# A change to a kernel

A Trainium2 kernel in Tile. Each change is traced through the code before it is run; then its result is given, and at the end why.

## The inputs

From the reference program:

~~~python
D_MODEL = 1024
BATCH = 1
SEQ = 512
DEPTH = 1
SSD_EXPAND = 2
D_INNER = SSD_EXPAND * D_MODEL
SSD_HEAD_DIM = 64
SSD_HEADS = D_INNER // SSD_HEAD_DIM
SSD_GROUPS = 4
SSD_HEADS_PER_GROUP = SSD_HEADS // SSD_GROUPS
D_STATE = 128
D_CONV = 5
SSD_CHUNK = 128
CONV_DIM = D_INNER + 2 * SSD_GROUPS * D_STATE
NORM_EPS = 1e-5
ATTN_HEAD_DIM = 64
DIL_PATTERNS = ((128, 1), (512, 4), (2048, 16))
N_PATTERNS = len(DIL_PATTERNS)
HEADS_PER_PATTERN = 4
ATTN_HEADS = N_PATTERNS * HEADS_PER_PATTERN
ATTN_WIDTH = ATTN_HEADS * ATTN_HEAD_DIM
ATTN_OUT_WIDTH = HEADS_PER_PATTERN * ATTN_HEAD_DIM
D_FF = 4 * D_MODEL
N_BRANCHES = 2
IN_SPLITS = (D_INNER, CONV_DIM, SSD_HEADS, SSD_HEADS, ATTN_WIDTH, ATTN_WIDTH, ATTN_WIDTH, N_BRANCHES * D_MODEL)
IN_COLS = sum(IN_SPLITS)
kernel_name = "hybrid_ssd_dilated_attn_gated_deepnorm"
_drawn_inputs = setup_inputs
def setup_inputs(seed: int = 0) -> dict:
    key = jax.random.key(seed)
    ks = jax.random.split(key, 24)
    beta = (8.0 * DEPTH) ** -0.25
    nrm = lambda k, shape: jax.random.normal(k, shape, dtype=jnp.float32)
    def dt_bias(k):
        dt = jnp.exp(jax.random.uniform(k, (SSD_HEADS,), minval=math.log(1e-3), maxval=math.log(1e-1)))
        return dt + jnp.log(-jnp.expm1(-dt))
    return {
        "x": nrm(ks[0], (BATCH, SEQ, D_MODEL)),
        "w_in": nrm(ks[1], (D_MODEL, IN_COLS)) * D_MODEL ** -0.5,
        "b_gate": 0.02 * nrm(ks[2], (N_BRANCHES * D_MODEL,)),
        "conv_w": nrm(ks[3], (D_CONV, CONV_DIM)) * D_CONV ** -0.5,
        "conv_b": 0.02 * nrm(ks[4], (CONV_DIM,)),
        "dt_bias_f": dt_bias(ks[5]),
        "dt_bias_b": dt_bias(ks[6]),
        "a_log_f": jnp.log(jax.random.uniform(ks[7], (SSD_HEADS,), minval=1.0, maxval=16.0)),
        "a_log_b": jnp.log(jax.random.uniform(ks[8], (SSD_HEADS,), minval=1.0, maxval=16.0)),
        "d_skip": 1.0 + 0.1 * nrm(ks[9], (SSD_HEADS,)),
        "ssd_norm_w": 1.0 + 0.1 * nrm(ks[10], (D_INNER,)),
        "w_proj_ssd": nrm(ks[11], (D_INNER, D_MODEL)) * D_INNER ** -0.5 * beta,
        "w_proj_attn": nrm(ks[12], (ATTN_OUT_WIDTH, D_MODEL)) * ATTN_OUT_WIDTH ** -0.5 * beta,
        "w_out": nrm(ks[13], (D_MODEL, D_MODEL)) * D_MODEL ** -0.5 * beta,
        "ln1_g": 1.0 + 0.1 * nrm(ks[14], (D_MODEL,)),
        "ln1_b": 0.02 * nrm(ks[15], (D_MODEL,)),
        "w_up": nrm(ks[16], (D_MODEL, D_FF)) * D_MODEL ** -0.5 * beta,
        "w_down": nrm(ks[17], (D_FF, D_MODEL)) * D_FF ** -0.5 * beta,
        "ln2_g": 1.0 + 0.1 * nrm(ks[18], (D_MODEL,)),
        "ln2_b": 0.02 * nrm(ks[19], (D_MODEL,)),
    }
def setup_inputs(seed=0):
    import zlib
    import numpy as np
    out = dict(_drawn_inputs(seed))
    spreads = {}
    factors = {'b_gate': 8.0,
     'conv_b': 8.0,
     'd_skip': 6.31,
     'ssd_norm_w': 3.61,
     'ln1_b': 2.86,
     'ln2_b': 2.859}
    for name, (base, spread) in spreads.items():
        noise = np.random.default_rng([zlib.crc32(name.encode()), seed]).standard_normal(out[name].shape)
        drawn = base * np.exp(spread * noise) if base else spread * noise
        out[name] = __import__('jax').numpy.asarray(drawn.astype(out[name].dtype))
    for name, factor in factors.items():
        out[name] = (out[name] * factor).astype(out[name].dtype)
    return out
~~~

## The kernel

This version passes the check below. Parts that the changes do not touch are left out, as marked.

~~~python
import math
from contextlib import ExitStack
import numpy as np
import concourse.bass as bass
import concourse.tile as tile
from concourse import mybir
from concourse._compat import with_exitstack
F32 = mybir.dt.float32
F32R = mybir.dt.float32r
AF = mybir.ActivationFunctionType
ALU = mybir.AluOpType
AX = mybir.AxisListType
P = 128
S = 512
D = 1024
KT = D // P
NCH = S // P
# ... lines 18 to 29 left out
PRIO = 100
TAIL = 4
VC = 416
QT = 1.36
QUOTA = [4, 4, 5, 15]
V_CW, V_CB, V_BG, V_DSK, V_NW = 0, 120, 144, 160, 176
def f32(ap):
    return ap.bitcast(F32)
@with_exitstack
def hybrid_layer_kernel(ctx: ExitStack, tc: tile.TileContext, t: dict, out: bass.AP):
    nc = tc.nc
    act, dve, pool, pe, dma = nc.scalar, nc.vector, nc.gpsimd, nc.tensor, nc.sync
    const = ctx.enter_context(tc.tile_pool(name="const", bufs=1))
    wp = ctx.enter_context(tc.tile_pool(name="wp", bufs=2))
    dram = ctx.enter_context(tc.tile_pool(name="dram", bufs=1, space=bass.MemoryType.DRAM))
    ident = const.tile([P, P], F32, name="ident")
# ... lines 46 to 48 left out
    dr_acr = dram.tile([64, S], F32, name="dr_acr")
    dr_ear = dram.tile([64, S], F32, name="dr_ear")
    dr_qk = dram.tile([12, P, S], F32, name="dr_qk")
    dr_v = dram.tile([S, 768], F32, name="dr_v")
    dr_gate = dram.tile([16, P, S], F32, name="dr_gate")
    dr_st = dram.tile([S, 8], F32, name="dr_st")
    dr_w0 = dram.tile([S, 4], F32, name="dr_w0")
    fillers = [("q", j) for j in range(6)] + [("k", j) for j in range(6)] + [("g", j) for j in range(16)]
    def col_tile(kind, j):
        base = {"z": 0, "x": 16, "B": 32, "C": 36, "q": 40, "k": 46, "g": 52}[kind]
        return t["w_in"][base + j]
    class Stream:
        def __init__(self):
            self.srcs, self.raw, self.hl, self.n, self.end = [], {}, {}, 0, None
        def add(self, ap, width=1024, hold=None):
            self.srcs.append((ap, width, hold))
        def load(self, i):
            if i < len(self.srcs) and i not in self.raw and (self.end is None or i < self.end):
                ap, width, hold = self.srcs[i]
                r = wp.tile([P, 1024], F32, name=f"wraw{i}", tag="wraw", bufs=3)
                self.raw[i] = r
# ... lines 70 to 76 stand in the diff
            if i < len(self.srcs) and i not in self.hl and (self.end is None or i < self.end):
                self.load(i)
                ap, width, hold = self.srcs[i]
                if hold and hold[0] not in held:
                    return
                r = self.raw[i]
                if hold:
                    h = held[hold[0]].tile([P, 1024], F32R, name=f"wh{i}", tag=f"h{hold[1]}", bufs=1)
                    l = held[hold[0]].tile([P, 1024], F32R, name=f"wl{i}", tag=f"l{hold[1]}", bufs=1)
                else:
# ... lines 87 to 104 stand in the diff
            self.prep(i)
            for j in range(i, i + 4):
                self.load(j)
            for j in range(i + 1, i + 1 + ahead):
                self.prep(j)
# ... lines 110 to 115 stand in the diff
        hl = [(sl(wh, k), rl) for k, (rh, rl) in enumerate(rs)]
        lh = [(sl(wl, k), rh) for k, (rh, rl) in enumerate(rs)]
        a, b = (hl, lh) if late == "w" else (lh, hl)
        seq = [p for pair in zip(hh, a) for p in pair] + b
        for n, (l, r) in enumerate(seq):
            ins = pe.matmul(ps, l, r, start=(first and n == 0), stop=(last and n == len(seq) - 1))
            if n % 6 == 5 and n < len(seq) - 1:
                last_mm[0] = ins
                yield QT
        last_mm[0] = ins
    def mm3(ps, ls, rs, first=True, last=True, check=True):
        n = len(ls)
        for i, ((lh, ll), (rh, rl)) in enumerate(zip(ls, rs)):
            pe.matmul(ps, lh, rh, start=(first and i == 0), stop=False, skip_group_check=not check)
            pe.matmul(ps, lh, rl, start=False, stop=False, skip_group_check=not check)
            ins = pe.matmul(ps, ll, rh, start=False, stop=(last and i == n - 1), skip_group_check=not check)
        return ins
    edge = ctx.enter_context(tc.tile_pool(name="edge", bufs=1, side="right"))
    edge.tile([P, 56], F32, name="edge")
    vq_ctx = ExitStack()
    vq = vq_ctx.enter_context(tc.tile_pool(name="vq", bufs=1, side="right"))
    ps_ctx = ExitStack()
    psp = ps_ctx.enter_context(tc.tile_pool(name="psp", bufs=2, space=bass.MemoryType.PSUM))
    def ps_tile(tag, name, bufs):
        return psp.tile([P, 512], F32, name=name, tag=tag, bufs=bufs)
    pa = ExitStack()
    cp = pa.enter_context(tc.tile_pool(name="cp", bufs=1))
    tri = cp.tile([P, 5, P], F32, name="tri")
    vec = cp.tile([P, 192], F32, name="vec")
    dtv = cp.tile([P, P], F32, name="dtv", tag="dtv", bufs=1)
    t_le, t_ge, t_gt, t_lt, ones = (tri[:, i, :] for i in range(5))
    xp = pa.enter_context(tc.tile_pool(name="xp", bufs=1))
    se = pa.enter_context(tc.tile_pool(name="se", bufs=2))
    class Work:
        late = None
        def tile(self, shape, dt, name, tag, bufs):
            home = se if tag in ("sq", "x", "acc", "B", "C") else self.late
            return home.tile(shape, dt, name=name, tag=tag, bufs=bufs)
    sp = Work()
    plan0 = [("B", 0), ("C", 0)] + [("x", j) for j in range(4)]
    mix = []
    nf = 0
    for g in range(GROUPS):
        conv = [] if g == 3 else [("B", g + 1), ("C", g + 1)] + [("x", 4 * g + 4 + j) for j in range(4)]
        light = [] if g else [("z", j) for j in range(4)]
        nz = [] if g == 3 else [("z", 4 * g + 4 + j) for j in range(4)]
        fl = fillers[nf:nf + QUOTA[g]]
        nf += QUOTA[g]
        while nz or fl:
            light += fl[:1] + nz[:1]
            fl, nz = fl[1:], nz[1:]
        seq, na, nb = [], len(light), len(conv)
        while light or conv:
            if light and (not conv or (na - len(light)) * (nb + 1) <= (nb - len(conv) + 1) * (na - 1)):
                seq.append(light.pop(0))
            else:
                seq.append(conv.pop(0))
        mix.append(seq)
    for k, j in plan0 + mix[0] + mix[1] + mix[2] + mix[3]:
        ws.add(col_tile(k, j))
    xh = [xp.tile([P, S], F32R, name=f"xh{k}") for k in range(KT)]
    xl = [xp.tile([P, S], F32R, name=f"xl{k}") for k in range(KT)]
    xs_hl = list(zip(xh, xl))
    warm = sp.tile([P, S], mybir.dt.bfloat16, name="warm", tag="sq", bufs=2)
    dve.memset(warm, 0.0)
    ps_w = ps_tile("tp", "ps_warm", 3)
# ... lines 182 to 230 stand in the diff
                for kind, ps, w in two:
                    pe.matmul(ps, w[wx][:, wk], xx[k], start=(k == 0 and n == 0), stop=(k == KT - 1 and n == 2))
        return two
    def v_dt_stage(two):
        LO, HI = slice(0, 256), slice(256, 512)
        a11, a12, a21, a22 = xr[:, 0:4, LO], xr[:, 4:8, LO], xr[:, 0:4, HI], xr[:, 4:8, HI]
# ... lines 237 to 274 stand in the diff
            for q in range(2):
                ps = chain[name][q][:, :VC]
                for k in range(4):
                    if p in straight:
                        k0, q0 = straight[p]
                        ts_ = slice((q0 + q) * P, (q0 + q + 1) * P)
# ... lines 281 to 319 stand in the diff
        dve.scalar_tensor_tensor(e, w1, -1.0, e, op0=ALU.add, op1=ALU.subtract)
        act.activation(w1, w1, AF.Ln)
        act.activation(d1, w1, AF.Exp, scale=-1.0)
        dve.tensor_mul(e, e, d1)
        dve.tensor_sub(w1, w1, e)
        dve.scalar_tensor_tensor(tok[:, :, 0:64], xb, 0.0, w1, op0=ALU.max, op1=ALU.add)
        dve.tensor_mul(tok[:, :, 64:128], tok[:, :, 0:64], na.unsqueeze(1).to_broadcast([P, NCH, 64]))
    def cumsum_stage():
        pc = ps_tile("tp", "ps_cum", 3)
        p4 = pc.rearrange("p (a c m) -> p a c m", a=2, c=NCH)
        af, ab = tok[:, :, 64:96], tok[:, :, 96:128]
        pe.matmul(p4[:, 0, :, 0:32], t_le, af, start=True, stop=True)
        pe.matmul(p4[:, 0, :, 32:64], t_ge, ab, start=True, stop=True)
        pe.matmul(p4[:, 1, :, 0:32], t_gt, af, start=True, stop=True)
        pe.matmul(p4[:, 1, :, 32:64], t_lt, ab, start=True, stop=True)
        act.copy(acr, p4[:, 0])
        act.activation(wdec, p4[:, 1], AF.Exp)
        dve.tensor_mul(wdec, wdec, tok[:, :, 0:64])
        pq = ps_tile("tp", "ps_tot", 3)
        pe.matmul(pq[:, :256].rearrange("p (c m) -> p c m", c=NCH), ones, tok[:, :, 64:128], start=True, stop=True)
        act.activation(etot.rearrange("p c m -> p (c m)"), pq[:, :256], AF.Exp)
        yield
        pr = ps_tile("tp", "ps_row", 3)
        for c in range(NCH):
            pe.transpose(pr[:64, c * P:(c + 1) * P], acr[:, c, :], ident)
        dve.tensor_scalar(acr[:, :, 32:64], acr[:, :, 32:64], -1.0, None, op0=ALU.mult)
        rows = sp.tile([64, S], F32, name="rows", tag="xw", bufs=1)
        act.copy(rows, pr[:64, :])
        dma.dma_start(dr_acr, rows)
        erows = sp.tile([64, S], F32, name="erows", tag="xwh", bufs=2)
        act.activation(erows, pr[:64, :], AF.Exp)
        dma.dma_start(dr_ear, erows)
    fm = {}
    def conv_silu(ps, ci, dst):
        w = lambda k: vec[:, V_CW + ci * 5 + k:V_CW + ci * 5 + k + 1]
        acc = sp.tile([P, S], F32, name=f"acc{ci}", tag="acc", bufs=2)
        act.activation(acc, ps, AF.Identity, bias=vec[:, V_CB + ci:V_CB + ci + 1], scale=w(2))
        for k, (o0, o1, i0, i1) in ((0, (2, S, 0, S - 2)), (1, (1, S, 0, S - 1)), (3, (0, S - 1, 1, S)), (4, (0, S - 2, 2, S))):
            dve.scalar_tensor_tensor(acc[:, o0:o1], ps[:, i0:i1], w(k), acc[:, o0:o1], op0=ALU.mult, op1=ALU.add)
        act.activation(dst, acc, AF.Tanh)
        dve.scalar_tensor_tensor(dst, dst, 1.0, acc, op0=ALU.add, op1=ALU.mult)
    def tile_task(kind, j):
        wh, wl = ws.get()
        ps = ps_tile("mm", f"ps_{kind}{j}", 3)
        yield from quarters(ps, wh, wl, xs_hl)
        evict(kind, j, ps)
        yield QT
    def evict(kind, j, ps):
        if kind == "x":
            dst = sp.tile([P, S], F32, name=f"x{j}", tag="x", bufs=8)
            conv_silu(ps, j, dst)
            fm["x", j] = dst
        elif kind in "BC":
            dst = sp.tile([P, S], F32, name=f"{kind}{j}", tag=kind, bufs=2)
            conv_silu(ps, (16 if kind == "B" else 20) + j, dst)
            fm[kind, j] = dst
        elif kind == "z":
            th = ys[j]
            act.activation(th, ps, AF.Tanh, scale=0.5)
            dve.scalar_tensor_tensor(th, th, 1.0, ps, op0=ALU.add, op1=ALU.mult)
        elif kind == "g":
            st = xp.tile([P, S], F32, name=f"g{j}", tag="stage", bufs=2)
            act.activation(st, ps, AF.Tanh, scale=0.5, bias=vec[:, V_BG + j:V_BG + j + 1])
            dma.dma_start(dr_gate[j], st)
        else:
            st = xp.tile([P, S], F32, name=f"{kind}{j}", tag="stage", bufs=2)
            sc = 0.125 if kind == "q" else 1.0
            if j < 2:
                act.activation(st, ps, AF.Copy, scale=sc)
            else:
                act.activation(st.rearrange("p (r i) -> p i r", r=4), ps.rearrange("p (i r) -> p i r", r=4), AF.Copy, scale=sc)
            dma.dma_start(dr_qk[{"q": 0, "k": 6}[kind] + j], st)
    last_mm = [None]
    def bg(seq):
        for k, j in seq:
            yield from tile_task(k, j)
    ch = lambda c: slice(c * P, (c + 1) * P)
# ... lines 397 to 400 left out
    def square_split(g):
        sqh = sp.tile([P, S], F32R, name=f"sqh{g}", tag="xw", bufs=1)
        sql = sp.tile([P, S], F32R, name=f"sql{g}", tag="G2", bufs=1)
        act.copy(sqh, tail[g])
        dve.tensor_sub(sql, tail[g], f32(sqh))
        if not onesr:
            onesr.append(cp.tile([P, P], F32R, name="onesr", tag="dtv", bufs=1))
            act.copy(onesr[0], ones)
        sq_hl[g] = sqh, sql
    def norm(g):
        ps = ps_tile("tp", f"ps_ms{g}", 3)
        for i, sq in enumerate(sq_hl.pop(g)):
            pe.matmul(ps, onesr[0], sq, start=(i == 0), stop=(i == 1))
        rr = sp.tile([P, S], F32, name=f"rr{g}", tag="sq", bufs=2)
        act.activation(rr, ps, AF.Ln, bias=epsv[:, 0:1], scale=1.0 / 512.0)
        act.activation(rr, rr, AF.Exp, scale=-0.5)
        for j in range(4 * g, 4 * g + 4):
            dve.scalar_tensor_tensor(ys[j], ys[j], vec[:, V_NW + j:V_NW + j + 1], rr, op0=ALU.mult, op1=ALU.mult)
    def y_out(ys_):
        pys = []
        for n, (g, pr, xt, ms, sqs) in enumerate(ys_):
            py = ps_tile(*(("y", f"ps_y{4 * g + pr}", 2) if n < 2 else ("tp", f"ps_y{4 * g + pr}", 3)))
            for c in range(NCH):
                for hh in range(2):
                    hs = slice((pr * 2 + hh) * HD, (pr * 2 + hh + 1) * HD)
                    pe.matmul(py[hh * HD:(hh + 1) * HD, ch(c)], xt[c][:, hs], ms[hh][:, ch(c)], start=True, stop=True)
            pys.append(py)
        for (g, pr, xt, ms, sqs), py in zip(ys_, pys):
            j = 4 * g + pr
            dve.tensor_add(fm["x", j], fm["x", j], py)
    def gate(ys_):
        for g, pr, xt, ms, sqs in ys_:
            j = 4 * g + pr
            dve.tensor_mul(ys[j], ys[j], fm["x", j])
            sq = sp.tile([P, S], F32, name=f"sq{j}", tag="sq", bufs=2)
# ... lines 436 to 438 left out
            sqs.append(sq)
# ... lines 440 to 449 left out
            be_of[j] = sp.tile([P, 2, S], F32, name=f"be{j}", tag="be", bufs=2)
            for hh in range(2):
                dma.dma_start(be_of[j][hh * HD:(hh + 1) * HD], dr_ear.rearrange("(d h) s -> h d s", d=2)[2 * j + hh:2 * j + hh + 1].to_broadcast([HD, 2, S]))
    def ssd(g):
        xs = [fm["x", 4 * g + j] for j in range(4)]
        B, C = fm["B", g], fm["C", g]
        ps = ps_tile("tp", f"ps_bt{g}", 3)
# ... lines 457 to 462 left out
        ps = ps_tile("tp", f"ps_cb{g}", 3)
# ... lines 464 to 475 left out
        for c0 in range(0, NCH, 2):
# ... lines 477 to 480 left out
            for ps, c in zip(pss, (c0, c0 + 1)):
                xtok = sp.tile([P, S], F32, name=f"xt{g}_{c}", tag="xt", bufs=4)
                act.copy(xtok, ps)
                xt.append(xtok)
            yield 2.0
        bc = lambda ap: ap.unsqueeze(2).to_broadcast([P, 8, HD])
# ... lines 487 to 489 left out
        def weigh(i, d, c):
            hs = slice(d * 32 + g * 8, d * 32 + g * 8 + 8)
            xw = sp.tile([P, S], F32, name=f"xw{g}_{d}_{c}", tag="xw", bufs=1)
            dve.tensor_mul(h3(xw), h3(xt[c]), bc(wdec[:, c, hs]))
            xwh = sp.tile([P, S], F32R, name=f"xwh{g}_{d}_{c}", tag="xwh", bufs=2)
            xwl = sp.tile([P, S], F32R, name=f"xwl{g}_{d}_{c}", tag="xwl", bufs=2)
            ins = act.copy(xwh, xw)
            dve.tensor_sub(xwl, xw, f32(xwh))
            xws.append((xwh, xwl))
            return ins
        weigh(*steps[0])
        ready = late[0]
        for n, (i, d, c) in enumerate(steps):
            hs = slice(d * 32 + g * 8, d * 32 + g * 8 + 8)
            if n < 5:
                ins = weigh(*steps[n + 1])
            yield 3.0
            ps = ps_tile("tp", f"ps_st{g}_{d}_{c}", 3)
            mm3(ps, [(bth[:, ch(c)], btl[:, ch(c)])], [xws[n]])
            nx = c + 1 if d == 0 else c - 1
            pv = sp.tile([P, S], F32, name=f"pv{g}_{d}_{nx}", tag="pv", bufs=6)
            if i == 0:
                act.copy(pv, ps)
            else:
                pool.tensor_mul(h3(pv), h3(prev[d, c]), bc(etot[:, c, hs]))
                with tc.high_priority(PRIO):
# ... lines 516 to 524 left out
        def head(pr, hh):
            h = g * 8 + pr * 2 + hh
            bf, bb = rows_of.pop((h, 0)), rows_of.pop((h, 1))
            U = sp.tile([P, S], F32, name=f"U{h}", tag="U", bufs=2)
            tag, bufs = (("G1", 4), ("G1", 4), ("xwh", 2), ("xwl", 2))[pr]
            G1 = sp.tile([P, S], F32, name=f"G1_{h}", tag=tag, bufs=bufs)
            for c in range(NCH):
                act.activation(U[:, ch(c)], bb[:, ch(c)], AF.Identity, bias=acr[:, c, 32 + h:33 + h])
            for c in range(NCH):
                dve.scalar_tensor_tensor(U[:, ch(c)], bf[:, ch(c)], acr[:, c, h:h + 1], U[:, ch(c)], op0=ALU.subtract, op1=ALU.min)
            load_rows(h + 2)
            act.activation(U, U, AF.Exp)
            for c in range(NCH):
                act.activation(G1[:, ch(c)], cb[0][:, c, :], AF.Copy, scale=tok[:, c, h:h + 1])
            if g == GROUPS - 1:
                for c in range(NCH):
                    dve.scalar_tensor_tensor(G1[:, ch(c)], cb[1][:, c, :], tok[:, c, 32 + h:33 + h], G1[:, ch(c)], op0=ALU.mult, op1=ALU.add)
            else:
                G2 = sp.tile([P, S], F32, name=f"G2_{h}", tag="G2", bufs=1)
                for c in range(NCH):
                    act.activation(G2[:, ch(c)], cb[1][:, c, :], AF.Copy, scale=tok[:, c, 32 + h:33 + h])
# ... lines 546 to 550 left out
        for pr in range(4):
# ... lines 552 to 556 left out
            be = be_of.pop(j)
            load_be(j + 1)
            po = [ps_tile("tp", f"ps_yo{j}_{d}", 3) for d in range(2)]
            for d in range(2):
                for c in range(1 - d, NCH - d):
# ... lines 562 to 566 left out
            dve.scalar_tensor_tensor(xs[pr], xs[pr], vec[:, V_DSK + j:V_DSK + j + 1], be[:, 0, :], op0=ALU.mult, op1=ALU.add)
            ms = []
            with tc.issue_after(ins.ins):
                ms.append(head(pr, 0))
# ... lines 571 to 575 left out
            ms.append(head(pr, 1))
            yield 7.0
            pend.append((g, pr, xt, ms, sqs))
        late[0] = pend
    def run(a, b, ta, tb):
        ua = ub = 0.0
        a, b = iter(a), iter(b)
        la = lb = True
        while la or lb:
            if la and (not lb or ua / ta <= ub / tb):
                try:
                    ua += next(a)
                except StopIteration:
                    la = False
            else:
                try:
                    ub += next(b)
                except StopIteration:
                    lb = False
    with tc.manual_schedule(engines={mybir.EngineType.PE}):
        v_dt_stage(first_tiles())
        vq_ctx.close()
        yp_ctx = ExitStack()
        yp = yp_ctx.enter_context(tc.tile_pool(name="yp", bufs=1, side="right", reuse_waits="tile"))
        ys = [yp.tile([P, S], F32, name=f"y{j}", tag="y", bufs=17) for j in range(16)]
# ... lines 601 to 607 stand in the diff
            rest = len(mix[g]) - (TAIL if g == 3 else 0)
            run(ssd(g), bg(mix[g][:rest]), 86.5 if g else 93.5, 4 * QT * rest)
        y_out(late[0])
        gate(late[0])
        for n, (k, j) in enumerate(mix[3][rest:]):
            for _ in tile_task(k, j):
                pass
            if n == 0:
                square_split(3)
            if n == 1:
                norm(3)
    pa.close()
    a_order = [(d, i) for i in range(2) for d in range(3)] + [(d, i) for d in range(3, 8) for i in range(2)]
    for n, (d, i) in enumerate(a_order):
        if n == 12:
            for q in range(2):
                ws.add(t["w_pa"][q], hold=("wb", q))
        ws.add(t["w_ps"][d, i])
        if n >= 12:
            ws.add(t["w_out"][n - 8], hold=("wo", n - 12))
    for k in range(4):
        ws.add(t["w_out"][k])
        if 0 < k <= NU:
            ws.add(t["w_up"][k - 1], hold=("wu", k - 1))
    mp = ExitStack()
    mx = mp.enter_context(tc.tile_pool(name="mx", bufs=1, reuse_waits="tile"))
# ... lines 634 to 641 left out
    for j in range(16):
        yl.append(yp.tile([P, S], F32R, name=f"yl{j}", tag="y", bufs=17))
        act.copy(yh[j], ys[j])
# ... lines 645 to 649 left out
    def attention():
# ... lines 651 to 656 left out
        def load_qk(n):
            dma.dma_start(qk[n][0], dr_qk[n])
            dma.dma_start(qk[n][1], dr_qk[6 + n])
# ... lines 660 to 666 left out
        b12 = ap.tile([P, 8, P], F32, name="b12")
        ptc = {(gg, jj): ap.tile([P, 4, P], F32, name=f"pt{gg}_{jj}") for gg in range(2) for jj in range(4)}
        tts = [ap.tile([P, 4, P], F32, name=f"tt{n}", tag="tt", bufs=3) for n in range(3)]
        st0 = ap.tile([P, NCH, 2, 4], F32, name="st0")
        stc = ap.tile([P, 2, 2, 4, 4], F32, name="stc")
        nm0 = ap.tile([P, NCH, 4], F32, name="nm0")
# ... lines 673 to 677 left out
        w0 = ap.tile([P, NCH, 4], F32, name="w0")
# ... lines 679 to 681 left out
        dma.dma_start(b0, t["bias0"])
        load_qk(1)
        dma.dma_start(b12, t["bias12"])
        kr = [(max(0, P * b - 64), min(S, P * b + 192)) for b in range(NCH)]
        yield 4.0
        def pair_tiles(n, name):
            tag, bufs = (("tp", 3), ("y", 2))[n]
            return [ps_tile(tag, f"{name}_{hh}", bufs) for hh in range(2)]
        for i in range(2):
            qf, kf = qk[i]
            for bp in range(2):
                pss = pair_tiles(bp, f"ps_s0_{i}{bp}")
                for bb in range(2):
# ... lines 695 to 697 left out
                    for hh in range(2):
                        pr = slice(hh * HD, (hh + 1) * HD)
                        pe.matmul(pss[hh][:, bb * 256 + o:bb * 256 + o + k1 - k0], qf[pr, b * P:(b + 1) * P], kf[pr, k0:k1], start=True, stop=True)
                for hh in range(2):
                    jj = 2 * i + hh
                    for bb in range(2):
# ... lines 704 to 708 left out
                        dve.reduce_max(st0[:, b, 0, jj:jj + 1], pt[:, :w], axis=AX.X)
                        nm = nm0[:, b, jj:jj + 1]
                        dve.tensor_scalar(nm, st0[:, b, 0, jj:jj + 1], -1.0, None, op0=ALU.mult)
                        act.activation(pt[:, :w], pt[:, :w], AF.Exp, bias=nm, accum_out=st0[:, b, 1, jj:jj + 1])
                yield 3.5
        dma.dma_start(vc, dr_v.rearrange("(i r) d -> i r d", r=4)[:, :, 0:512])
        dma.dma_start(v0[:, 1:4, :], dr_v[64:448, 512:768].rearrange("(c p) d -> p c d", p=P))
        dma.dma_start(v0[0:64, 0, :], dr_v[0:64, 512:768])
        dma.dma_start(v0[0:64, 4, :], dr_v[448:512, 512:768])
        dma.dma_start(dr_st.rearrange("(b p) m -> p b m", p=P), st0.rearrange("p b a j -> p b (a j)"))
# ... lines 719 to 837 left out
    def proj_a(d, i):
        wh, wl = ws.get()
        if i == 0:
            ps_a[d] = ps_tile("mm", f"ps_pa{d}", 3)
        ps = ps_a[d]
# ... lines 843 to 848 left out
    def proj_b(d):
        wh, wl = wb[d // 4]
# ... lines 851 to 853 left out
        ps = ps_tile("tp", f"ps_pb{d}", 3)
        mm3(ps, [(wh[:, (o + k) * P:(o + k + 1) * P], wl[:, (o + k) * P:(o + k + 1) * P]) for k in range(2)], list(zip(ath, atl)))
        dve.scalar_tensor_tensor(gb, gb, 1.0, ps, op0=ALU.add, op1=ALU.mult)
        dve.tensor_add(gb, gb, mixa[d])
        mixl.append(mx.tile([P, S], F32R, name=f"mixl{d}", tag="mix", bufs=9))
# ... lines 859 to 870 left out
    held["wb"] = wb_ctx.enter_context(tc.tile_pool(name="wbp", bufs=1, reuse_waits="tile"))
# ... lines 872 to 874 left out
        for _ in proj_a(d, i):
# ... lines 876 to 882 left out
    lp = ctx.enter_context(tc.tile_pool(name="lp", bufs=1, side="right", reuse_waits="tile"))
# ... lines 884 to 890 left out
    hf = hf_ctx.enter_context(tc.tile_pool(name="hf", bufs=1, side="right", reuse_waits="tile")).tile([P, KT, S], F32, name="hf")
# ... lines 892 to 898 left out
    def layer_norm_(r, g, eps, tag):
        st = lp.tile([P, 2, 6], F32, name=f"st{tag}", tag="bst", bufs=2)
# ... lines 901 to 910 left out
    ws.end = len(ws.srcs)
# ... lines 912 to 920 left out
    def out_mm(i, k, wh, wl):
        ts_ = slice(i * P, (i + 1) * P)
        for c in range(2):
            cs = slice(c * 512, (c + 1) * 512)
# ... lines 925 to 936 left out
    def out_tail(i):
# ... lines 938 to 941 left out
        for c in range(2):
            cs = slice(c * 512, (c + 1) * 512)
            dve.scalar_tensor_tensor(h1[i][:, cs], h1[i][:, cs], 2.0 * ALPHA, pso[i][c], op0=ALU.mult, op1=ALU.add)
        layer_norm(h1[i], g1, 0, f"a{i}")
    def h1_transpose(i):
        ts_ = slice(i * P, (i + 1) * P)
# ... lines 948 to 959 left out
        for _ in quarters(ps[:, ts_], wh, wl, [(h[:, ts_], l[:, ts_]) for h, l in ht_hl], "h"):
# ... lines 961 to 974 left out
    fp = ctx.enter_context(tc.tile_pool(name="fp", bufs=1, reuse_waits="tile"))
# ... lines 976 to 991 left out
    LO, HI = slice(0, 256), slice(256, 512)
# ... lines 993 to 1001 left out
    def act_sums():
        a11, a12, a21, a22 = hf[:, 0:4, LO], hf[:, 4:8, LO], hf[:, 0:4, HI], hf[:, 4:8, HI]
# ... lines 1004 to 1018 left out
            raw_w[n, j] = wp.tile([P, 1024], F32, name=f"pr{n}_{j}", tag="wraw", bufs=3)
# ... lines 1020 to 1022 left out
    def slot(name):
# ... lines 1024 to 1027 left out
            return [qp.tile([P, 1024], F32R, name=f"{name}{x}", tag=f"c{x}", bufs=2) for x in "hl"]
        s_ = slot_n[0] % 3
        slot_n[0] += 1
        if s_ < 2:
            return [wp.tile([P, 1024], F32R, name=f"{name}{x}", tag=f"w{x}", bufs=2) for x in "hl"]
        return [fp.tile([P, 1024], F32R, name=f"{name}{x}", tag=f"x{x}", bufs=1) for x in "hl"]
# ... lines 1034 to 1066 left out
    def qmul(ps, a, n, w, first):
        src, k0, cs = mov[a]
# ... lines 1069 to 1083 left out
    def up_seg(n, seg):
# ... lines 1085 to 1108 left out
        elif seg == 2:
            x, _, z, v5, v2 = px[n]
# ... lines 1111 to 1133 left out
    SEQ = [1, 5, 6, 3, 7, 2, 4]
    def acts(ch):
        return r2[ch, 0][:, :, LO], r2[ch, 1][:, :, LO], r2[ch, 0][:, :, HI], r2[ch, 1][:, :, HI]
    def operands(ch, p):
        a11, a12, a21, a22 = acts(ch)
        b11, b12, b21, b22 = [quarter.get((ch, x)) for x in ("B11", "B12", "B21", "B22")]
# ... lines 1140 to 1143 left out
    def sums(ch, p):
        a11, a12, a21, a22 = acts(ch)
        b11, b12, b21, b22 = [quarter.get((ch, x)) for x in ("B11", "B12", "B21", "B22")]
# ... lines 1147 to 1157 left out
        load = {3: "B11", 7: "B12", 2: "B22", 4: "B21"}.get(p)
        if load:
            load_quarter(ch + 1, load)
    def split(ch, p):
        a, w = operands(ch, p)
        ah = fp.tile([P, 4, 256], F32R, name=f"ah{ch}{p}", tag="ah", bufs=2)
        al = fp.tile([P, 4, 256], F32R, name=f"al{ch}{p}", tag="al", bufs=2)
# ... lines 1165 to 1169 left out
            l = qp.tile([P, 1024], F32R, name=f"cl{ch}{p}{j}", tag="cl", bufs=2)
# ... lines 1171 to 1174 left out
    def prepare(ch, n):
# ... lines 1176 to 1179 left out
        ops = split(ch, SEQ[n])
# ... lines 1181 to 1183 left out
    chain = {}
    OUTS = {1: ("X", (0, 0, 1)), 5: ("Z", (1, 1, 1)), 6: ("X", (0, 1, -1)), 3: ("Z", (0, 1, 1)), 7: ("X", (1, 1, -1)), 2: ("Z", (0, 0, 1)), 4: ("X", (1, 0, 1))}
    touched = set()
    def product(ch, p, ops):
        ah, al, wc = ops
        name, (rows, c, sign) = OUTS[p]
        first = p in (1, 5, 2)
        if first:
            chain[name] = [bank(n, f"ps_p{name}{ch}{p}_{n}") for n in BANKS[name]]
        pss = chain[name]
        for j in range(2):
            for q in range(2):
                ts_ = slice(q * P, (q + 1) * P)
                for kk in range(2):
                    ws_ = slice(kk * 512, kk * 512 + 512)
                    k = 2 * j + kk
                    mm3(pss[q], [(ah[:, k, ts_], al[:, k, ts_])], [(wc[j][0][:, ws_], wc[j][1][:, ws_])], first=(first and k == 0), last=(k == 3), check=first)
            if j == 0:
                yield
        op = ALU.add if sign > 0 else ALU.subtract
        for q, ps in enumerate(pss):
            h = h1[rows * 2 + q][:, c * 512:(c + 1) * 512]
            if (rows, c, q) in touched:
                dve.tensor_tensor(h, h, ps, op=op)
            else:
                touched.add((rows, c, q))
                dve.scalar_tensor_tensor(h, h, ALPHA, ps, op0=ALU.mult, op1=op)
# ... lines 1211 to 1223 left out
    with tc.manual_schedule(engines={mybir.EngineType.PE}):
# ... lines 1225 to 1238 left out
        ops = split(0, SEQ[0])
# ... lines 1240 to 1248 left out
    with tc.manual_schedule(engines={mybir.EngineType.PE}):
        for c in range(3):
            for q in range(4):
# ... lines 1252 to 1267 left out
                if q < 3:
                    ops = prepare(c, 2 * q + 1)
                pair_prep(n + 1, 0)
                up_seg(n, 2)
                if q < 3:
                    for _ in product(c, SEQ[2 * q + 1], ops):
                        pass
                    ops = prepare(c, 2 * q + 2)
                else:
# ... lines 1277 to 1282 left out
                    ops = prepare(c, 7)
# ... lines 1284 to 1289 left out
    def split_pair(n):
        i = DN_ORDER[n] - 4
        src = r2[3, i // 2][:, (i % 2) * 2:(i % 2) * 2 + 2, :]
        if n % 2:
            fh = fp.tile([P, 2, S], F32R, name=f"fh{n}", tag="ah", bufs=2)
            fl = fp.tile([P, 2, S], F32R, name=f"fl{n}", tag="al", bufs=2)
        else:
            hl = fp.tile([P, 4, S], F32R, name=f"fhl{n}", tag="r1", bufs=2)
# ... lines 1298 to 1301 left out
    def ln_half(i, c, mv):
        cs = slice(c * 512, (c + 1) * 512)
# ... lines 1304 to 1306 left out
    def down_mm(ps, i, n, w, q, width):
        ts_ = slice(i * P, (i + 1) * P)
# ... lines 1309 to 1338 left out
def _constants():
# ... lines 1340 to 1342 left out
    tri = np.stack([np.eye(P), le, ge, gt, lt, np.ones((P, P))], axis=1).astype(np.float32)
# ... lines 1344 to 1350 left out
    return tri, b0.astype(np.float32), np.concatenate([b1, b2], axis=1).astype(np.float32)
# ... lines 1352 to 1389 left out
~~~

## The check

Each version is built for the chip and then run in the instruction-level simulator with its race detector on. The run must end, and the outputs must be finite and agree with the reference within bounds. A version can fail by a data race, a semaphore race, a deadlock, NaN or inf, wrong values, a read of memory that it has not written, or a refusal by the build. The simulator fills memory that was never written with NaN and refuses most reads of bytes that still belong to an earlier tile. Tile gives a tile its slot at its first write; tiles of one tag take their slots in the order in which the code first writes them, while other ready work may be reordered; a deadlock over slots is found when the kernel is built. The race detector takes semaphore waits and drains, with what follows from them, as order. Queue order serves between TensorE's matmuls and transposes, except in the row-tile case below; on another engine it does not order a compute instruction's write after an earlier compute instruction's read, whatever the distance. It also counts as data races, when nothing orders them, two engines on one PSUM bank and 32-partition quadrant, reads included; two matmuls from different row tiles of one tiling mode into one bank and quadrant; and two Pool instructions in which different Q7 cores both read or both write the same 16 partitions, the cores being counted from each operand's start partition. A wait on an engine's compute instruction covers its earlier compute instructions. Most reads of SBUF or PSUM bytes last written under another tensor's name are refused, padding included.

## Change 1, to the kernel above

~~~diff
--- before.py
+++ after.py
@@ -70,7 +70,7 @@
                 if i > 1:
                     dma.dma_start(r[:, :width], ap)
                 else:
-                    (dma if i else act).dma_start(r[:, :512], ap[:, :512])
+                    act.dma_start(r[:, :512], ap[:, :512])
         def load_rest(self, i):
             dma.dma_start(self.raw[i][:, 512:], self.srcs[i][0][:, 512:])
         def prep(self, i):
@@ -87,18 +87,17 @@
                     h = wp.tile([P, 1024], F32R, name=f"wh{i}", tag="wh", bufs=2)
                     l = wp.tile([P, 1024], F32R, name=f"wl{i}", tag="wl", bufs=2)
                 with tc.high_priority(PRIO):
-                    if i > 1:
-                        act.copy(h[:, :width], r[:, :width])
-                        dve.tensor_sub(l[:, :width], r[:, :width], f32(h[:, :width]))
-                    else:
-                        if i:
-                            act.copy(h[:, :512], r[:, :512])
-                        else:
-                            dve.tensor_copy(h[:, :512], r[:, :512])
-                        self.second = act.copy(h[:, 512:width], r[:, 512:width])
-                        dve.tensor_sub(l[:, :512], r[:, :512], f32(h[:, :512]))
-                        dve.tensor_sub(l[:, 512:width], r[:, 512:width], f32(h[:, 512:width]))
+                    a = act.copy(h[:, :width], r[:, :width])
+                    v = dve.tensor_sub(l[:, :width], r[:, :width], f32(h[:, :width]))
+                if i < 4:
+                    pin("a", a)
+                    pin("v", v)
                 self.hl[i] = (h, l)
+        def halves(self, i):
+            h = wp.tile([P, 1024], F32R, name=f"wh{i}", tag="wh", bufs=2)
+            l = wp.tile([P, 1024], F32R, name=f"wl{i}", tag="wl", bufs=2)
+            self.hl[i] = (h, l)
+            return h, l, self.raw[i]
         def get(self, ahead=1):
             i = self.n
             self.n += 1
@@ -110,6 +109,18 @@
             return self.hl.pop(i)
     held = {}
     ws = Stream()
+    pinned = {}
+    def pin(key, ins):
+        if key in pinned:
+            tc.add_manual_dep(ins.ins, pinned[key], mybir.DependencyInfo(mybir.DependencyClass.NoSync, mybir.DependencyReason.DATA), reason="order")
+        pinned[key] = ins.ins.name
+        return ins
+    def on_act(fn, *args, **kw):
+        with tc.high_priority(PRIO):
+            return pin("a", fn(*args, **kw))
+    def on_dve(fn, *args, **kw):
+        with tc.high_priority(PRIO):
+            return pin("v", fn(*args, **kw))
     def quarters(ps, wh, wl, rs, late="w", first=True, last=True):
         sl = lambda w, k: w[:, k * P:(k + 1) * P]
         hh = [(sl(wh, k), rh) for k, (rh, rl) in enumerate(rs)]
@@ -182,49 +193,56 @@
     for _ in range(WARM):
         pe.matmul(ps_w, warm[:, :P], warm, start=True, stop=True)
     xr = vq.tile([P, KT, S], F32, name="xr")
-    for k in range(KT):
-        if k:
-            dma.dma_start(xr[:, k, :], t["xT"][:, k, :])
-        else:
-            dma.dma_start(xr[:, k, :256], t["xT"][:, k, :256])
-            dma.dma_start(xr[:, k, 256:], t["xT"][:, k, 256:])
-        if k == 0:
-            ws.load(0)
-            ws.load(1)
-        elif k == 3:
+    dma.dma_start(xr[:, 0, :256], t["xT"][:, 0, :256])
+    dma.dma_start(xr[:, 0, 256:], t["xT"][:, 0, 256:])
+    ws.load(0)
+    ws.load(1)
+    for k in range(1, KT):
+        if k == 4:
             ws.load_rest(0)
             ws.load_rest(1)
-    dma.dma_start(vec, t["vec"])
-    dma.dma_start(dtv, t["dtv"].to_broadcast([P, P]))
+        dma.dma_start(xr[:, k, :], t["xT"][:, k, :])
+    ws.load(2)
     wvq = {}
     for i, c in ((0, 0), (0, 1), (1, 1), (1, 0)):
         wvq[i, c] = vq.tile([P, 4, VC], F32, name=f"wv{i}{c}")
         dma.dma_start(wvq[i, c].rearrange("p k n -> p (k n)"), t["w_vd"][i, c])
         if i == c == 0:
-            ws.load(2)
-            dma.dma_start(tri, t["tri"][:, 1:6, :])
-            dma.dma_start(ident, t["tri"][:, 0, :])
-    def split_x(k):
-        if k < KT:
-            with tc.high_priority(PRIO):
-                for cs in ((slice(0, S),) if k else (slice(0, 256), slice(256, S))):
-                    act.copy(xh[k][:, cs], xr[:, k, cs])
-                dve.tensor_sub(xl[k], xr[:, k, :], f32(xh[k]))
-    dve.tensor_scalar(vec[:, V_CW:V_DSK], vec[:, V_CW:V_DSK], 0.5, None, op0=ALU.mult)
+            dma.dma_start(vec, t["vec"])
+    dma.dma_start(dtv, t["dtv"].to_broadcast([P, P]))
+    dma.dma_start(tri, t["tri"][:, 1:6, :])
+    dma.dma_start(ident, t["tri"][:, 0, :])
     tok = cp.tile([P, NCH, P], F32, name="tok")
     acr = cp.tile([P, NCH, 64], F32, name="acr")
     wdec = cp.tile([P, NCH, 64], F32, name="wdec")
     etot = cp.tile([P, NCH, 64], F32, name="etot")
     def first_tiles():
-        split_x(0)
-        ws.prep(0)
-        with tc.issue_after(ws.second.ins):
-            split_x(1)
-        two = []
-        for n, kind in enumerate("BC"):
-            two.append((kind, ps_tile("mm", f"ps_{kind}0", 3), ws.get(0)))
-        for k in range(2, KT):
-            split_x(k)
+        FH, SH = slice(0, 512), slice(512, 1024)
+        bh, bl, br = ws.halves(0)
+        ch_, cl, cr = ws.halves(1)
+        def x_sub(k):
+            on_dve(dve.tensor_sub, xl[k], xr[:, k, :], f32(xh[k]))
+        def low(l, r, h, cs):
+            on_dve(dve.tensor_sub, l[:, cs], r[:, cs], f32(h[:, cs]))
+        for cs in (slice(0, 256), slice(256, S)):
+            on_act(act.copy, xh[0][:, cs], xr[:, 0, cs])
+        on_act(act.copy, ch_[:, FH], cr[:, FH])
+        on_dve(dve.tensor_copy, bh[:, FH], br[:, FH])
+        x_sub(0)
+        low(bl, br, bh, FH)
+        low(cl, cr, ch_, FH)
+        for k in range(1, 4):
+            on_act(act.copy, xh[k], xr[:, k, :])
+            x_sub(k)
+        on_dve(dve.tensor_copy, bh[:, SH], br[:, SH])
+        on_act(act.copy, ch_[:, SH], cr[:, SH])
+        low(bl, br, bh, SH)
+        for k in range(4, KT):
+            on_act(act.copy, xh[k], xr[:, k, :])
+            x_sub(k)
+            if k == 4:
+                low(cl, cr, ch_, SH)
+        two = [(kind, ps_tile("mm", f"ps_{kind}0", 3), ws.get(0)) for kind in "BC"]
         for k in range(KT):
             wk = slice(k * P, (k + 1) * P)
             for n, (wx, xx) in enumerate(((0, xh), (0, xl), (1, xh))):
@@ -237,38 +255,28 @@
         b11, b12, b21, b22 = wvq[0, 0], wvq[0, 1], wvq[1, 0], wvq[1, 1]
         straight = {1: (0, 0), 2: (4, 0), 4: (4, 2)}
         w_of = {1: b11, 5: b11, 6: b11, 3: b22, 7: b12, 2: b21, 4: b11}
-        a_of = {5: a21, 6: a21, 3: a21, 7: a11}
+        a_of = {5: a21, 6: a21, 3: a12, 7: a11}
         outs = {1: ("X", 0, 0, 1.0), 5: ("Z", 1, 1, 1.0), 6: ("X", 0, 1, -1.0), 3: ("Z", 0, 1, 1.0), 7: ("X", 1, 1, -1.0), 2: ("Z", 0, 0, 1.0), 4: ("X", 1, 0, 1.0)}
-        order = [1, 5, 6, 3, 7, 2, 4]
-        chain = {"X": [], "Z": []}
-        xb = vq.tile([P, NCH, 64], F32, name="xb")
-        ops = {}
-        def v_prepare(p):
-            with tc.high_priority(PRIO):
-                h = vq.tile([P, 4, VC], F32R, name=f"vh{p}", tag="vh", bufs=2)
-                l = vq.tile([P, 4, VC], F32R, name=f"vl{p}", tag="vl", bufs=2)
-                sa = None
-                if p in a_of:
-                    sa = vq.tile([P, 2, 4, 256], F32R, name=f"vs{p}", tag="vs", bufs=2)
-                    act.copy(sa[:, 0], a_of[p])
-                    dve.tensor_sub(sa[:, 1], a_of[p], f32(sa[:, 0]))
-                act.copy(h, w_of[p])
-                dve.tensor_sub(l, w_of[p], f32(h))
-                if p == 1:
-                    dve.tensor_sub(a21, a21, a22)
-                    dve.tensor_add(b11, b11, b12)
-                elif p == 5:
-                    dve.tensor_sub(a21, a21, a11)
-                    dve.tensor_add(b11, b11, b22)
-                    pool.dma_start(b12, b22, accum_op=ALU.add)
-                elif p == 6:
-                    dve.scalar_tensor_tensor(a11, a21, -1.0, a22, op0=ALU.mult, op1=ALU.subtract)
-                    dve.tensor_add(a21, a12, a21)
-                    pool.dma_start(b11, b21, accum_op=ALU.add)
-            ops[p] = h, l, sa
-        def v_product(p):
-            h, l, sa = ops.pop(p)
-            name, row, col, sign = outs[p]
+        chain, wops, aops, vo = {}, {}, {}, {}
+        spare = [xr[:, 4 + n, LO].rearrange("p (c m) -> p c m", c=NCH) for n in range(4)]
+        xb = spare[3]
+        def w_high(p):
+            h = vq.tile([P, 4, VC], F32R, name=f"vh{p}", tag="vh", bufs=2)
+            l = vq.tile([P, 4, VC], F32R, name=f"vl{p}", tag="vl", bufs=2)
+            wops[p] = h, l
+            on_act(act.copy, h, w_of[p])
+        def w_low(p):
+            h, l = wops[p]
+            on_dve(dve.tensor_sub, l, w_of[p], f32(h))
+        def a_high(p):
+            sa = aops[p] = vq.tile([P, 2, 4, 256], F32R, name=f"vs{p}", tag="vs", bufs=3)
+            on_act(act.copy, sa[:, 0], a_of[p])
+        def a_low(p):
+            sa = aops[p]
+            on_dve(dve.tensor_sub, sa[:, 1], a_of[p], f32(sa[:, 0]))
+        def product(p):
+            h, l = wops[p]
+            name = outs[p][0]
             first = p in (1, 5, 2)
             if first:
                 chain[name] = [ps_tile(*(("tp", f"ps_v{name}{p}{q}", 3) if name == "X" else ("y", f"ps_v{name}{p}{q}", 2))) for q in range(2)]
@@ -281,39 +289,125 @@
                         ah, al = xh[k0 + k][:, ts_], xl[k0 + k][:, ts_]
                     else:
                         ts_ = slice(q * P, (q + 1) * P)
-                        ah, al = sa[:, 0, k, ts_], sa[:, 1, k, ts_]
+                        ah, al = aops[p][:, 0, k, ts_], aops[p][:, 1, k, ts_]
                     for n, (x_, w_) in enumerate(((ah, h), (al, h), (ah, l))):
                         pe.matmul(ps, x_, w_[:, k, :], start=(first and k == n == 0), stop=(k == 3 and n == 2), skip_group_check=not first)
-                i = row * 2 + q
-                st = vq.tile([P, VC], F32, name=f"vo{p}{q}", tag="vo", bufs=4)
-                act.activation(st, ps, AF.Copy, scale=sign)
-                dst = dr_v[i * P:(i + 1) * P, col * VC:min(768, (col + 1) * VC)]
-                src = st[:, :dst.shape[1]]
-                if p in (3, 7, 2):
-                    pool.dma_start(dst, src, accum_op=ALU.add)
+            vo[p] = vq.tile([P, 2, VC], F32, name=f"vo{p}", tag="vo", bufs=3)
+        def save(p, q):
+            name, row, col, sign = outs[p]
+            on_act(act.activation, vo[p][:, q, :], chain[name][q][:, :VC], AF.Copy, scale=sign)
+            if q:
+                n = min(768, (col + 1) * VC) - col * VC
+                dst = dr_v[row * 256:(row + 1) * 256, col * VC:col * VC + n].rearrange("(q p) n -> p q n", p=P)
+                if p in (6, 7, 2):
+                    pool.dma_start(dst, vo[p][:, :, :n], accum_op=ALU.add)
                 else:
-                    dma.dma_start(dst, src)
-                if col:
-                    if p in (5, 6):
-                        dve.tensor_add(xb[:, i, :], st[:, VC - 64:], dtv[:, 0:64])
-                    else:
-                        dve.tensor_add(xb[:, i, :], st[:, VC - 64:], xb[:, i, :])
-        v_prepare(1)
-        x0 = tile_task("x", 0)
-        next(x0)
-        v_prepare(5)
-        for kind, ps, w in two:
-            evict(kind, 0, ps)
-        for _ in x0:
+                    dma.dma_start(dst, vo[p][:, :, :n])
+        def dt_add(p):
+            row = outs[p][1]
+            part = xb[:, row * 2:row * 2 + 2, :]
+            other = part if p in (6, 7) else dtv[:, 0:64].unsqueeze(1).to_broadcast([P, 2, 64])
+            on_dve(dve.tensor_add, part, vo[p][:, :, VC - 64:], other)
+        def conv_part(kind, ps, ci):
+            dst = sp.tile([P, S], F32, name=f"{kind}0", tag=kind, bufs=8 if kind == "x" else 2)
+            fm[kind, 0] = dst
+            acc = sp.tile([P, S], F32, name=f"acc{ci}", tag="acc", bufs=2)
+            w = lambda k: vec[:, V_CW + ci * 5 + k:V_CW + ci * 5 + k + 1]
+            def start():
+                on_act(act.activation, acc, ps, AF.Identity, bias=vec[:, V_CB + ci:V_CB + ci + 1], scale=w(2))
+            def taps(lo, hi):
+                for k, (o0, o1, i0, i1) in ((0, (2, S, 0, S - 2)), (1, (1, S, 0, S - 1)), (3, (0, S - 1, 1, S)), (4, (0, S - 2, 2, S)))[lo:hi]:
+                    on_dve(dve.scalar_tensor_tensor, acc[:, o0:o1], ps[:, i0:i1], w(k), acc[:, o0:o1], op0=ALU.mult, op1=ALU.add)
+            def tanh():
+                on_act(act.activation, dst, acc, AF.Tanh)
+            def end():
+                on_dve(dve.scalar_tensor_tensor, dst, dst, 1.0, acc, op0=ALU.add, op1=ALU.mult)
+            return start, taps, tanh, end
+        x0 = vq.tile([P, 2, 4, 256], F32R, name="vs0", tag="vs", bufs=3)
+        x0h, x0l = [x0[:, n].rearrange("p k c -> p (k c)") for n in range(2)]
+        on_act(act.copy, x0h, ws.raw[2])
+        on_dve(dve.tensor_sub, a21, a21, a22)
+        on_dve(dve.tensor_sub, x0l, ws.raw[2], f32(x0h))
+        ws.hl[2] = x0h, x0l
+        wx = ws.get(0)
+        ps_x0 = ps_tile("mm", "ps_x0", 3)
+        for _ in quarters(ps_x0, *wx, xs_hl):
             pass
-        for n, p in enumerate(order):
-            v_product(p)
-            if n + 2 < 7:
-                v_prepare(order[n + 2])
-        na = vq.tile([P, 64], F32, name="na")
+        (b_start, b_taps, b_tanh, b_end), (c_start, c_taps, c_tanh, c_end) = [conv_part(kind, ps, 16 if kind == "B" else 20) for kind, ps, w in two]
+        w_high(1)
+        a_high(5)
+        w_low(1)
+        on_dve(dve.tensor_scalar, vec[:, V_CW:V_DSK], vec[:, V_CW:V_DSK], 0.5, None, op0=ALU.mult)
+        a_low(5)
+        b_start()
+        c_start()
+        on_dve(dve.tensor_add, b11, b11, b12)
+        on_dve(dve.tensor_sub, a21, a21, a11)
+        w_high(5)
+        w_low(5)
+        pin("p", pool.dma_start(b11, b22, accum_op=ALU.add))
+        a_high(6)
+        pin("p", pool.dma_start(b12, b22, accum_op=ALU.add))
+        on_dve(dve.tensor_add, a12, a12, a21)
+        product(1)
+        w_high(3)
+        a_high(3)
+        w_low(3)
+        a_low(3)
+        save(1, 0)
+        save(1, 1)
+        product(5)
+        a_low(6)
+        on_dve(dve.scalar_tensor_tensor, a11, a21, -1.0, a22, op0=ALU.mult, op1=ALU.subtract)
+        save(5, 0)
+        save(5, 1)
+        w_high(6)
+        a_high(7)
+        w_low(6)
+        pool.dma_start(b11, b21, accum_op=ALU.add)
+        a_low(7)
+        product(3)
+        w_high(7)
+        w_low(7)
+        save(3, 0)
+        save(3, 1)
+        product(6)
+        b_taps(0, 4)
+        dt_add(5)
+        dt_add(3)
+        save(6, 0)
+        save(6, 1)
+        w_high(2)
+        b_tanh()
+        w_low(2)
+        b_end()
+        product(7)
+        save(7, 0)
+        w_high(4)
+        c_taps(0, 3)
+        w_low(4)
+        save(7, 1)
+        c_taps(3, 4)
+        c_tanh()
+        x_start, x_taps, x_tanh, x_end = conv_part("x", ps_x0, 0)
+        x_start()
+        ws.prep(3)
+        dt_add(6)
+        dt_add(7)
+        c_end()
+        product(2)
+        save(2, 0)
+        save(2, 1)
+        x_taps(0, 4)
+        product(4)
+        x_tanh()
+        x_end()
+        save(4, 0)
+        save(4, 1)
+        na = xr[:, 4, 256:320]
         act.activation(na, dtv[:, 64:128], AF.Exp)
         dve.tensor_scalar(na, na, -1.0, None, op0=ALU.mult)
-        e, w1, d1 = [vq.tile([P, NCH, 64], F32, name="dt" + n) for n in ("e", "w1", "d1")]
+        e, w1, d1 = spare[:3]
         act.activation(e, xb, AF.Abs)
         act.activation(e, e, AF.Exp, scale=-1.0)
         dve.tensor_scalar(w1, e, 1.0, None, op0=ALU.add)
@@ -601,7 +695,7 @@
         sp.late = pa.enter_context(tc.tile_pool(name="sp", bufs=2, reuse_waits="tile"))
         cums = cumsum_stage()
         for n, _ in enumerate(bg(plan0[3:])):
-            if n in (3, 6):
+            if n in (6, 9):
                 next(cums, None)
     with tc.manual_schedule(engines={mybir.EngineType.PE}):
         for g in range(GROUPS):
~~~

### Trace

1. The hunks, in order.
- `load`: the first halves of sources 0 and 1 are both issued from `act`; tag `wraw`, bufs=3.
- `prep`: one copy and one subtract for every i, pinned for i<4; the new `halves` makes `wh`/`wl` tiles (bufs=2).
- `pin`, `on_act`, `on_dve`: NoSync order chains per key.
- Input DMAs are reordered; `split_x` and the early scaling of `vec` are removed; `first_tiles` is written out by hand.
- `v_dt_stage`: `a_of[3]` becomes `a12`; `xb`, `e`, `w1`, `d1`, `na` move into `xr`; tag `vs` goes from 2 to 3 bufs.
- `save`, `dt_add`, `conv_part`; `vo` becomes [P,2,416] with bufs=3; accumulating stores for (6,7,2); a hand-written sequence.
- The cumsum steps move from n in (3,6) to (6,9).

2. Stream bookkeeping. `halves(0)` and `halves(1)` fill `hl`, so `get(0)` finds `prep` idle. `get` for i=0 loads 0..3. `wraw3` takes the slot of `wraw0` after `low(bl, br, bh, SH)`. For i=1, `wraw4` takes the slot of `wraw1` after `low(cl, cr, ch_, SH)`. For i=2, `hl[2]` is preset, and `wraw5` follows `x0l`. The first writes run in order 0, 1, 2, 3. `x0h` views [P,2,4,256] as 1024 columns, equal to the raw width. Both halves of `bh`, `bl`, `ch_`, `cl` and all eight `xh`/`xl` are written before the matmuls. `prep(3)` takes a `wh` slot that the B matmuls have freed.

3. Is the Strassen algebra on the activation side kept? `a21 -= a22` gives A21−A22, split by `a_high(5)` and `a_low(5)`. Then `a21 -= a11` gives T = A21−A22−A11, read by `a_high(6)` and by the later `a_low(6)`; nothing writes `a21` between them. `a12 += a21` gives A12+T, which is the old p=3 operand, formerly held in `a21`. `a11 = -T - a22` = A11−A21 is written after `a_low(6)` and before `a_high(7)`. All four operands match the old ones.

4. Weight side. `w_low(1)` precedes `b11 += b12`; `w_high(5)` and `w_low(5)` read B11+B12. The pool DMA `b11 += b22` follows, then `b12 += b22`. `w(6)` reads B11+B12+B22, and `b11 += b21` follows `w_low(6)` and feeds `w(4)`. `w(3)`=B22, `w(7)`=B12+B22, `w(2)`=B21, as before. An accumulating DMA from `pool` into `b11` already stood in the passing code, and Tile tracks the same tile with its reads and writes.

5. Chains and stores. X accumulates p1, p6, p7, p4; Z accumulates p5, p3, then restarts at p2 with `first`. The order is now 1,5,3,6,7,2,4, which keeps each chain's internal order. Each save is traced before the next product on its chain: `save(5,*)` before `product(3)`, `save(1,*)` before `product(6)`, `save(6,*)` before `product(7)`, `save(7,1)` before `product(4)`. Destination (0,1): p3 plain first, p6 accumulates. (1,1): p5 plain, p7 accumulates. (0,0): p1 plain, p2 accumulates. (1,0): p4 plain. For col=1, n = 768−416 = 352; rows 256·row..+256 with `(q p)` match i = row·2+q. `dt_add(5)` and `dt_add(3)` seed with `dtv`; 6 and 7 add to the same rows. Columns 352..416 of `vo` are written by both saves.

6. Aliases in `xr`. `xb` = `xr[:, 7, LO]` lies in `a12`. Its first write, `dt_add(5)`, follows `a_low(3)`, the last reader of `a12`, and all four chunks are written before `Abs`. `e`, `w1`, `d1` are rows 4..6 of LO. `na` = `xr[:, 4, 256:320]` lies in `a22`, last read by the `a11` update. All bytes carry the name `xr` and were written by DMA, so no foreign-name read arises.

7. Slots of `vs` (3): x0, vs5, vs6, vs3, vs7. vs3 (`a_high(3)`) needs x0 released by the `ps_x0` matmuls, which need only `x0l`. vs7 needs vs5, released by `product(5)`, whose inputs `w_low(5)` and `a_low(5)` come earlier in the chains. No cycle appears.

8. Slots of `vh`/`vl` (2). Write order is 1,5,3,6,7,2,4. vh3 needs `product(1)`; vh6 needs `product(5)`; vh7 needs `product(3)`; vh2 needs `product(6)`; vh4 needs `product(7)`. Each product is traced before the write that waits on it. `product(3)` needs `save(5,*)`, which sits on act before `w_high(6)`. `product(7)` needs `save(6,*)`, earlier than `w_high(2)`.

9. Slots of `vo` (3). First writes are 1,5,3,6,7,2,4. vo6 takes vo1's slot after its store. vo7 needs vo5 free: its store and `dt_add(5)`, both earlier. vo2 needs `dt_add(3)`. vo4 needs `dt_add(6)` and the accumulating store, traced earlier.

10. Slots of `acc` (2): acc16 and acc20 start early; acc0 at `x_start` needs `b_end`, which stands before it on dve and needs only `b_tanh`. PSUM `mm` holds B, C, x0: three of three, and the next tile `x1` follows `b_taps`. `tp` holds `ps_warm` plus two X banks; `y` holds Z(5), and Z(2) waits for `save(3,*)`. PSUM readers on act (`b_start`) and dve (`b_taps`) are ordered through `acc`; for saves against PE, Tile tracks the bank.

11. `vec` scaling: the 0.5 multiply is traced before `b_start`, once, and the closures only form access patterns earlier. The `vec` DMA precedes it.

12. Space in `vq`, per partition. `vs` grows from 16384 to 24576 bytes (+8192). `vo` goes from 4×1664 = 6656 to 3×3328 = 9984 (+3328). Removed: `xb`, `e`, `w1`, `d1` 4×1024 and `na` 256, 4352 in all. Net +7168 bytes. Live at that point: xr 16384, wvq 26624, vh/vl 26624, vs 24576, vo 9984, giving 104192; wp 12288+16384 = 28672; xh/xl 32768; cp about 9 KiB; se with sq 4096, x 16384, acc 4096, B and C 8192, giving 32768; ident 512; edge 224. cp: tri 2560, vec 768, dtv 512, tok 2048, acr, wdec, etot 3072 = 8960. The sum is 104192+28672+32768+8960+32768+512+224 = 208096. The xp tag `stage` adds 4096, giving 212192. The Trainium skill page "SBUF — State Buffer" gives about 208 KiB usable, about 212,800 bytes. The margin is about 600 bytes. Lines 46 to 48, including further const tiles such as `epsv`, are left out.

13. Cumsum timing. `bg(plan0[3:])` has three tasks with four yields each (24 matmuls: yields at n=5, 11, 17, plus the last), so n runs 0..11. At n=6 the first part runs to its `yield`; at n=9 the rest completes. Both indices are reached.

14. The pin `("p")` orders two pool DMAs on one queue without sync; they write different tiles and only read `b22`. `ins.ins` is used the same way on act results in the passing code; on DMA results the printed lines do not show it.

15. Weighing. Algebra, aliases and slot orders close. The riskiest access is `dt_add(5)` into `xr[:, 7, LO]`, closed by `a_low(3)` earlier in the pinned chain on the same tile. The remaining risk is the space margin of about 600 bytes, which the printed tiles fit. The forecast is a pass.

Verdict before the run: it passes the check (chance of passing: 70 in 100).

### Result

The version passed the check. It also gave the right result on a Trainium2 chip.

## Why change 1 passed

A near version deadlocked:

~~~text
DeadlockException: Deadlock detected!
Tile onesr_2100 (needed by I-2101, InstTensorCopy from kernel.py::500) is waiting for a slot of tag 'dtv' of pool 'cp' (bufs=1); all of that tag's slots are held by dtv_89.
Tile wraw6_594 (needed by I-595, InstDMACopy from kernel.py::71) is waiting for a slot of tag 'wraw' of pool 'wp' (bufs=3); all of that tag's slots are held by wraw3_190, wraw4_193, wraw5_247.
Tile vo7_470 (needed by I-471, InstActivation from kernel.py::120) is waiting for a slot of tag 'vo' of pool 'vq' (bufs=3); all of that tag's slots are held by vo3_400, vo5_362, vo6_432.
[cut]
~~~

From that version to this one:

~~~diff
--- before.py
+++ after.py
@@ -346,7 +346,7 @@
         w_high(5)
         w_low(5)
-        pool.dma_start(b11, b22, accum_op=ALU.add)
+        pin("p", pool.dma_start(b11, b22, accum_op=ALU.add))
         a_high(6)
-        pool.dma_start(b12, b22, accum_op=ALU.add)
+        pin("p", pool.dma_start(b12, b22, accum_op=ALU.add))
         on_dve(dve.tensor_add, a12, a12, a21)
         product(1)
@@ -374,4 +374,6 @@
         product(6)
         b_taps(0, 4)
+        dt_add(5)
+        dt_add(3)
         save(6, 0)
         save(6, 1)
@@ -391,6 +393,6 @@
         x_start()
         ws.prep(3)
-        for p in (5, 3, 6, 7):
-            dt_add(p)
+        dt_add(6)
+        dt_add(7)
         c_end()
         product(2)
@@ -694,5 +696,5 @@
         cums = cumsum_stage()
         for n, _ in enumerate(bg(plan0[3:])):
-            if n in (3, 6):
+            if n in (6, 9):
                 next(cums, None)
     with tc.manual_schedule(engines={mybir.EngineType.PE}):
~~~

The tightest place is tag `vo`, now `[P, 2, VC]` with `bufs=3` for seven tiles first written in the order 1, 5, 3, 6, 7, 2, 4. A tile frees its slot only after its last reader; for `vo5`, `vo3`, `vo6` and `vo7` that includes `dt_add`. `vo6` takes the slot of `vo1`, so `save(7, 0)` finds the three slots with `vo5`, `vo3` and `vo6` and needs one back. The lines `dt_add(5)` and `dt_add(3)`, placed after `b_taps(0, 4)` and before `save(6, 0)`, free those two in time.

The near version ran `for p in (5, 3, 6, 7): dt_add(p)` after `ws.prep(3)`. `pin("v", ...)` chains DVE work in code order, so `dt_add(5)` stood behind `c_taps(3, 4)` and the subtract of `prep(3)`. That subtract needs its act copy, pinned behind `save(7, 0)`, which waited for a `vo` slot. The message names this: `vo7_470` waits, and the slots are "held by vo3_400, vo5_362, vo6_432". The `onesr` and `wraw6` waits are likely downstream; the message is cut.

The rule comes from the code (`bufs=3` with the pinned order) and the message: a write that finds all slots of its tag held needs one back, so at least one holder must have none of its last readers ordered behind that write. Tile found the cycle while building, so no program reached a chip.

The trace in hindsight. The forecast was right. Step 9 decided it: "vo7 needs vo5 free: its store and `dt_add(5)`, both earlier", the very wait the near version broke. Two steps are false in the word "only": in step 7 the `ps_x0` matmuls also read `x0h`, `xh` and `xl`, and in step 10 `b_end` is also pinned behind `w_low(2)`; neither wait closes a cycle. The sums of step 12 recount to 104192, 208096 and 212192, but its margin of about 600 bytes rested on left-out lines 46 to 48; the pass shows only that the build found room. The doubt of step 14 about `ins.ins` on a DMA result is settled: it builds. Step 15 ranked the alias in `xr` and the space margin highest; the near run points to the `vo` slots.

To carry over. When a change pins engine order by hand and rotates a tag through fewer slots than tiles, list for each new tile the last readers of the tile it replaces, and check that none is pinned behind the waiting write, directly or through the other engine's chain.
